# A change to a kernel

A Trainium2 kernel in raw Bass. Each change is traced through the code before it is run; then its result is given, and at the end why.

## The inputs

From the reference program:

~~~python
D_MODEL = 1024
BATCH = 1
SEQ = 256
DEPTH = 1
ML_HEADS = 4
ML_DQK = 128
ML_DV = 128
ML_W = ML_HEADS * ML_DQK
ML_CHUNK = 64
ML_CONV = 4
NSA_QH = 8
NSA_KVH = 2
NSA_DH = 64
NSA_GROUP = NSA_QH // NSA_KVH
NSA_W = NSA_QH * NSA_DH
NSA_KV_W = NSA_KVH * NSA_DH
CMP_BLOCK = 32
CMP_STRIDE = 16
CMP_HIDDEN = 256
SEL_BLOCK = 64
SEL_TOPN = 8
SEL_FORCE_BONUS = 1e4
WINDOW = 512
Q_BLOCK = 128
MEM_LEN = 256
MEM_HEADS = 4
MEM_DH = 128
MEM_W = MEM_HEADS * MEM_DH
N_EXPERTS = 32
TOP_K = 4
D_FF = D_MODEL
SWIGLU_ALPHA = 1.702
SWIGLU_LIMIT = 7.0
MOE_BLOCK = 256
N_BRANCH = 3
ROPE_THETA = 10000.0
EPS = 1e-6
NEG = -1e30
IN_SPLITS = (ML_W, ML_W, ML_HEADS * ML_DV, ML_HEADS * ML_DV, ML_HEADS, ML_HEADS,
             NSA_W, NSA_KV_W, NSA_KV_W, NSA_KV_W, NSA_KV_W, NSA_KV_W, NSA_KV_W, NSA_QH * 3,
             MEM_W, N_BRANCH * D_MODEL)
D_IN = sum(IN_SPLITS)
kernel_name = "hybrid_mlstm_nsa_memxattn_moe_block"
~~~

The reference program's inputs, by name, type and shape:

~~~text
x: float32 [1, 256, 1024]
mem: float32 [1, 256, 1024]
g_mix: float32 [1, 1024]
w_in: float32 [1, 1024, 6944]
ml_conv_w: float32 [1, 4, 1024]
ml_conv_b: float32 [1, 1024]
ml_b_i: float32 [1, 4]
ml_b_f: float32 [1, 4]
ml_g_out: float32 [1, 4, 128]
nsa_g_q: float32 [1, 64]
nsa_g_k: float32 [1, 3, 64]
cmp_pos_k: float32 [1, 32, 64]
cmp_w1_k: float32 [1, 32, 64, 256]
cmp_b1_k: float32 [1, 256]
cmp_w2_k: float32 [1, 256, 64]
cmp_pos_v: float32 [1, 32, 64]
cmp_w1_v: float32 [1, 32, 64, 256]
cmp_b1_v: float32 [1, 256]
cmp_w2_v: float32 [1, 256, 64]
g_mem: float32 [1, 1024]
w_mem_kv: float32 [1, 1024, 1024]
mem_g_q: float32 [1, 128]
mem_g_k: float32 [1, 128]
w_br_ml: float32 [1, 512, 1024]
w_br_nsa: float32 [1, 512, 1024]
w_br_mem: float32 [1, 512, 1024]
w_out: float32 [1, 1024, 1024]
g_ffn: float32 [1, 1024]
w_router: float32 [1, 1024, 32]
b_router: float32 [1, 32]
w_gu: float32 [1, 32, 1024, 2048]
b_gu: float32 [1, 32, 2048]
w_down: float32 [1, 32, 1024, 1024]
b_down: float32 [1, 32, 1024]
~~~

## The kernel

This version passes the check below. Parts that the changes do not touch are left out, as marked.

~~~python
from contextlib import ExitStack
import numpy as np
import concourse.bass as bass
from concourse import mybir
F32 = mybir.dt.float32
I32 = mybir.dt.int32
ALU = mybir.AluOpType
ACT = mybir.ActivationFunctionType
AX = mybir.AxisListType
P = 128
D = 1024
SEQ = 256
NT = SEQ // P
KT = D // P
# ... lines 15 to 19 left out
NCMP = (SEQ - CMP_BLOCK) // CMP_STRIDE + 1
CONV = 4
NE, TOPK = 32, 4
SLOT_TOK = 32
ITEMS = NE + SEQ * TOPK // SLOT_TOK
PAIRS = ITEMS // 2
PAD_AT = 27
PINNED = 3
SEATS = [0, 1, 2, 16, 8, 24, 12, 20, 28, 4, 22, 26, 6, 30, 10, 18, 14, 3, 27, 5, 11, 19, 13, 21, 29, 23, 7, 25, 9, 15, 17, 31]
assert sorted(SEATS) == list(range(NE)) and SEATS[:PINNED] == list(range(PINNED))
AT_PACK, AT_LAST, AT_TURN = NE, NE + PAIRS, NE + PAIRS + 1
# ... lines 31 to 33 left out
UNSEL = -4096.0
# ... lines 35 to 76 left out
TAIL = ["lT", "lg", "rank", "items", "count", "first", "rT", "it", "itw"]
BANK, TURN = {}, {}
for n, name in enumerate(JOBS + X1 + TAIL):
    if n < len(JOBS):
        BANK[name] = n % NB
    elif name == "wo11":
# ... lines 83 to 89 stand in the diff
def const_table():
    parts, at = {}, 0
    cols = []
    def add(name, a):
        nonlocal at
        full = np.zeros((P, a.shape[1]), np.float32)
        full[:a.shape[0]] = a
        parts[name] = (at, a.shape[1])
        at += a.shape[1]
        cols.append(full)
    p = np.arange(P)
    add("iota", np.tile(np.arange(ITEMS, dtype=np.float32), (P, 1)))
    add("pack", np.tile(np.float32(NE) ** np.arange(2, dtype=np.float32), (P, 1)))
    n = np.arange(NE)
    later = [m > PAD_AT for m in range(NE + 1)]
    add("later", np.tile(np.array(later[:NE] + later[1:], np.float32), (P, 1)))
    add("seat", np.tile(np.array(SEATS, np.float32), (P, 1)))
    add("seen", (p[:, None] - NE).astype(np.float32))
    add("nhalf", np.full((P, 1), -0.5, np.float32))
    add("full", np.tile(np.arange(SLOT_TOK, SEQ, SLOT_TOK, dtype=np.float32), (P, 1)))
    add("sum32", np.tile(np.eye(32, dtype=np.float32), (4, 1)))
    add("gap", np.zeros((P, 384 + SLOT_TOK - 192 - at), np.float32))
    key = ((NE - 1 - n) / NE + np.where(n < PINNED, 1 << (15 - np.minimum(n, PINNED)), 0)).astype(np.float32)
    add("key", np.tile(key, (P, 1)))
    add("strict", (p[:, None] < p[None, :]).astype(np.float32))
    causal = np.where(p[None, :] > p[:, None], np.float32(NEG), np.float32(0)).astype(np.float32)
    add("mask256", np.concatenate([np.zeros((P, P), np.float32), causal], 1))
    add("upper", (p[:, None] <= p[None, :]).astype(np.float32))
    ends = np.arange(NCMP) * CMP_STRIDE + CMP_BLOCK - 1
    ok = np.stack([ends[None, :] <= (p + P * i)[:, None] for i in range(NT)], 1)
    add("cmp01", ok.astype(np.float32).reshape(P, -1))
    add("cmpadd", np.where(ok, np.float32(0), np.float32(NEG)).astype(np.float32).reshape(P, -1))
    add("sum4", np.tile(np.eye(32, dtype=np.float32), (4, 1)))
    half = DH // 2
    inv = np.power(10000.0, (-np.arange(half, dtype=np.float32) / np.float32(half)).astype(np.float64))
    inv = inv.astype(np.float32)
    def rope(pos):
        ang = (pos.astype(np.float32)[:, None] * inv[None, :]).astype(np.float64)
        return np.cos(ang).astype(np.float32), np.sin(ang).astype(np.float32)
    for i in range(NT):
        c, s = rope(p + P * i)
        add(f"cos{i}", c)
        add(f"sin{i}", s)
    c, s = rope(np.tile(ends, KVH))
    add("cosc", c)
    add("sinc", s)
    add("mhalf", np.full((P, 8), -0.5, np.float32))
    add("ident", np.eye(P, dtype=np.float32))
    add("slots", np.tile(np.arange(SLOT_TOK, dtype=np.float32), (P, 2)))
    add("ones", np.ones((P, P), np.float32))
    return np.concatenate(cols, 1), parts
CONST, CPART = const_table()
FIRST = CPART["mhalf"][0], CPART["slots"][0]
LATE = CPART["mask256"][0]
KEPT = CPART["ident"][0] - LATE
VROWS = 92
LOOP_SP = 2176
SLOT_LAST = LOOP_SP + 11 * SLOT
SLOT_ODD_LAST = 11
def hybrid_layer(nc, A, const, out):
    with ExitStack() as ctx:
# ... lines 151 to 153 left out
        def S(name):
            if name not in sems:
                sems[name] = ctx.enter_context(nc.semaphore(name))
            return sems[name]
        pieces = [("sp_", 3712), (None, 512), ("uT", 2048), ("ring", NSLOT * SLOT), ("qk", 2048), ("vo", 2056),
                  ("cp", 8 * (SEQ + 3)), ("nqr", 1024), ("nkv", NT * 512), ("bg1", 2048), ("bg0", 2048), ("x_sb", 2048), ("mT", 2048),
# ... lines 160 to 163 left out
        pieces += [(None, spare), ("cst", CONST.shape[1] - LATE), ("gcol", KT)]
        mem = sb("mem", P, sum(n for _, n in pieces))
        where, a = {}, 0
        for name, n in pieces:
            where[name] = mem[:, a:a + n]
            a += n
        sp_, qk, vo, mT, cp, nqr, bg0, bg1 = [where[x] for x in ("sp_", "qk", "vo", "mT", "cp", "nqr", "bg0", "bg1")]
        kcv, vcol, bcg, cst, gcol = [where[x] for x in ("kcv", "vcol", "bcg", "cst", "gcol")]
        st = sb("st", P, 160)
        qk = qk.rearrange("p (j t) -> p j t", j=8)
        ring = where["ring"].rearrange("p (s n) -> p s n", n=SLOT)
        slots_at = [LOOP_SP + SLOT * (n + 1) for n in range(10)] + [LOOP_SP, SLOT_LAST]
        slot = [mem[:, a:a + SLOT] for a in slots_at]
        uT = where["uT"].rearrange("p (k t) -> p k t", k=KT)
        x_sb = where["x_sb"].rearrange("p (i d) -> p i d", i=NT)
        nkv = where["nkv"].rearrange("p (i n) -> p i n", i=NT)
        gsb = where["gsb"].rearrange("p (i n) -> p i n", i=NT)
        wr = where["wr"].rearrange("p (k n) -> p k n", k=KT)
        bif = where["bif"][0:4, :]
        late = sp_[:, 192:192 + LATE]
        route = sp_[:, 1232:2176]
# ... lines 185 to 188 left out
        idx = sb("idx", 1, AT_TURN + 1, dt=I32)
        banks = [ctx.enter_context(nc.psum_tensor(f"bank{i}", [P, 512], F32)) for i in range(NB)]
# ... lines 191 to 193 left out
        def C(name):
            a, n = CPART[name]
            return late[:, a:a + n] if a < LATE else cst[:, a - LATE:a - LATE + n]
        def bank(job):
            return banks[BANK[job]]
# ... lines 199 to 202 left out
        def was_read(eng, job):
            eng.wait_ge(bank_free[BANK[job]], TURN[job] + 1)
        def mid(ap, n):
            return ap.unsqueeze(1).to_broadcast([ap.shape[0], n, ap.shape[1]])
        def last(ap, n):
            return ap.unsqueeze(2).to_broadcast([ap.shape[0], ap.shape[1], n])
        ident = C("ident")
        ones = C("ones")
# ... lines 211 to 217 left out
        x1T = [a.rearrange("p (k t) -> p k t", t=SEQ) for a in (mq[:, 0:512], sp_[:, 640:1152], sc[:, 1024:2048])]
# ... lines 219 to 249 left out
        gws = sp_[:, 1312:1312 + SEQ]
# ... lines 251 to 263 left out
        Gm = sp_[:, 0:128].rearrange("p (i g n) -> p i g n", i=NT, g=2)
        STs = sp_[:, 128:384]
        xgT, xg_next = [sp_[:, 384 + 512 * n:896 + 512 * n].rearrange("p (c n) -> p c n", c=KT) for n in range(2)]
# ... lines 267 to 269 left out
        y_sb = mq[:, 0:1024]
        brow = [mq[:, 1024 + 512 * row:1536 + 512 * row] for row in range(2)]
        brow_in = (S("brow_even"), S("brow_odd"))
        lg = route[:, 0:64].rearrange("p (i e) -> p i e", i=NT)
        top = route[:, 64:80].rearrange("p (i e) -> p i e", i=NT)
        sel = route[:, 80:144].rearrange("p (i e) -> p i e", i=NT)
# ... lines 276 to 281 stand in the diff
        nit = route[0:32, 276:277]
        place = route[0:32, 282:283]
        seat = route[0:32, 284:285]
        Eit = sp_[0:32, 128:128 + ITEMS]
        Ait = route[0:32, 352:352 + ITEMS]
        cntc = route[0:32, 416:416 + SEQ // SLOT_TOK - 1]
        over = route[0:32, 456:456 + NE]
        Hs = route[0:32, 488:488 + NE]
        AA = route[0:32, 520:521 + 2 * NE]
        pairs = route[0:32, 936:937]
        half, whole = route[0:32, 932:933], route[0:32, 934:935]
        pad = route[0:32, 940:941]
        starts = route[0:32, 616:616 + 2 * NE]
        picked = route[0:32, 680:680 + 2 * NE].rearrange("p (a n) -> p a n", a=2)
        ends = route[0:32, 746:748]
        first, end = ends[:, 0:1], ends[:, 1:2]
        before = route[0:1, 752:752 + NE]
        nlast = route[0:1, 786:787]
        packs = route[0:1, 792:792 + ITEMS].rearrange("p (j g) -> p j g", g=2)
        packed = route[0:1, 856:856 + PAIRS]
        squares = sp_[:, 1152:2176]
        ACC = [[banks[2 * i + h] for h in range(2)] for i in range(NT)]
        BG, BX, BH = banks[4], banks[5], [banks[6], banks[7]]
# ... lines 305 to 309 left out
        def slot_no(q, odd):
            return q if not odd else NSLOT + q if q < 4 else 6 + q
        def load_chunk(sp, e, q, odd):
# ... lines 313 to 316 left out
            n_slot = slot_no(q, odd)
# ... lines 318 to 331 left out
        def _(sp):
            sp.dma_start(cst[:, FIRST[0] - LATE:FIRST[1] - LATE], const[:, FIRST[0]:FIRST[1]]).then_inc(S("first_in"), 16)
# ... lines 334 to 353 left out
            for n, (name, _) in enumerate(CHUNKS):
# ... lines 355 to 373 left out
                if n == 1:
# ... lines 375 to 378 left out
                    sp.dma_start(gcol, A["g_ffn"][0].rearrange("(p c) -> p c", c=KT)).then_inc(S("gcol_in"), 16)
# ... lines 380 to 400 left out
            for e in range(2):
                sp.dma_start(strips(brow[e]), b_gu[e:e + 1, :].rearrange("o (s n) -> (o s) n", s=4)).then_inc(brow_in[e], 16)
            sp.dma_start(late, const[:, 0:LATE]).then_inc(S("late_in"), 16)
            sp.dma_start(b_r, A["b_router"][0].partition_broadcast(P)).then_inc(S("late_in"), 16)
            for g in range(4):
                sp.dma_start(b_dn[32 * g:32 * g + 32, :], A["b_down"][0][:, 512 * (g % 2):512 * (g % 2) + 512]).then_inc(S("bdn_in"), 16)
# ... lines 407 to 416 left out
            def load_round(f, ahead, odd, final=False):
                for q in range(4):
                    sp.wait_ge(S("gu_done"), f * 4 + (q + 1))
                    load_chunk(sp, ahead, q, not odd)
                    if q == 2:
                        sp.wait_ge(S("brow_used"), f + 1)
                        sp.dma_start(strips(brow[not odd]),
                                     (b_gu[ahead:ahead + 1, :] if final is None else b_gu[bass.ds(ahead, 1), :]
                                      ).rearrange("o (s n) -> (o s) n", s=4)).then_inc(brow_in[not odd], 16)
                for q in (4, 5):
# ... lines 427 to 432 left out
                    else:
                        load_chunk(sp, ahead, q, not odd)
            def ordered_round(n, odd, final=False):
                turn = sp.value_load(idx[0:1, bass.ds(n, 1)], min_val=0, max_val=NE * ITEMS - 1)
                load_round(sp.snap(sp.to_reg(turn >> 5)), sp.snap(sp.to_reg(turn & 31)), odd, final)
            sp.wait_ge(S("first_turn"), 1)
            load_round(sp.value_load(idx[0:1, AT_TURN:], min_val=0, max_val=SEQ // SLOT_TOK - 1), PINNED - 1, True, final=None)
# ... lines 440 to 449 left out
        def _(pool):
            powers = [0]
            def power(ap, half="mhalf"):
                powers[0] += 1
                pool.wait_ge(S("mean_ready"), powers[0])
                nc.gpsimd.tensor_tensor(ap, ap, C(half)[0:ap.shape[0], 0:ap.shape[1]], ALU.pow).then_inc(S("rstd_done"), 1)
            pool.wait_ge(S("first_in"), 16)
# ... lines 457 to 473 left out
        def _(pe):
            at = [0]
# ... lines 476 to 481 left out
            def done(mm, job):
                mm.then_inc(bank_full[BANK[job]], 1)
# ... lines 484 to 506 left out
            pe.wait_ge(S("first_in"), 16)
# ... lines 508 to 705 left out
            def nsa_scores(h0):
# ... lines 707 to 713 left out
                for br in range(2):
                    for u in two:
                        mm = nc.tensor.matmul(late[u][:, 256 * br:256 * br + 256], qT[rows[u], j, P:SEQ],
                                              kT[rows[u], 2 * br + g, :], start=True, stop=True)
                        if br == 1:
                            done(mm, f"sA{h0 + u}")
# ... lines 720 to 723 left out
                for i in range(NT):
                    o = 256 + NCMP * i
                    for u in two:
                        mm = nc.tensor.matmul(early[u][:, o:o + NCMP], qT[rows[u], j, P * i:P * i + P],
                                              kcT[rows[u], NCMP * g:NCMP * g + NCMP], start=True, stop=True)
                        if i == NT - 1:
                            done(mm, f"sB{h0 + u}")
# ... lines 731 to 738 left out
            def nsa_out(h):
# ... lines 740 to 745 left out
                pair = (h - 1, h)
                o = [b[DH * (hh % 2):DH * (hh % 2) + DH, :] for hh in pair]
                t = [PTn[hh % 2] for hh in pair]
# ... lines 749 to 756 left out
                done(mm, f"nv{h // 2}")
# ... lines 758 to 769 left out
            def filler(job, half):
# ... lines 771 to 781 left out
                if half == 1:
                    done(mm, job)
# ... lines 784 to 791 left out
            for hh in range(2):
                for j in range(2):
# ... lines 794 to 801 left out
                    done(mm, job)
            mg = tiles(mergedT)
            def wo(hh, i):
# ... lines 805 to 809 left out
                done(mm, f"wo{hh}{i}")
# ... lines 811 to 823 left out
            for k in range(KT):
# ... lines 825 to 828 left out
                mm = nc.tensor.matmul(b[32 * g:32 * g + 32, 0:SEQ], wr[:, k, :], a, start=k < 4, stop=k >= 4)
            done(mm, "lT")
# ... lines 831 to 833 left out
            for i in range(NT):
                mm = nc.tensor.matmul(b[:, NE * i:NE * i + NE], lTs[:, P * i:P * i + P], C("sum32"), start=True, stop=True)
            done(mm, "lg")
            for name in ("pn00", "pn01", "pn10", "pn11", "wo00", "wo01", "wo10", "wo11"):
                was_read(pe, name)
            def gather_part(b, c, o, g):
                n = g.shape[2]
                for t in range(NT):
                    mm = nc.tensor.matmul(b[:, o:o + n], x2[:, t, P * c:P * c + P], g[:, t], start=t == 0, stop=t == NT - 1)
                return mm
            def bias(n, row):
                for s in range(4):
                    p = 32 * s
                    mm = nc.tensor.matmul(BH[n][p:p + 32, :], ones[p:p + 1, 0:32], brow[row][p:p + 1, :],
                                          start=False, stop=False, skip_group_check=True)
                mm.then_inc(S("brow_used"), 1)
            def trunk_turns(n_slot):
                return TRUNK_TURNS[n_slot] if n_slot < NSLOT else 0
            def landed(q, e, odd):
                n_slot = slot_no(q, odd)
                pe.wait_ge(w_full[n_slot], e * 8 + (8 if odd else 16 * (trunk_turns(n_slot) + 1)))
                return slot[n_slot]
            def up(q, e, n, odd):
                w = landed(q, e, odd).rearrange("p (c n) -> p c n", c=2)
                for c in range(2):
                    k = 2 * q + c
                    if k == 5:
                        pe.wait_ge(brow_in[odd], e * 8 + (8 if odd else 16))
                    for s in range(4):
                        mm = nc.tensor.matmul(BH[n][32 * s:32 * s + 32, :], xgT[:, k, 32 * n:32 * n + 32],
                                              w[:, c, 512 * s:512 * s + 512], start=k == 0, stop=k == KT - 1,
                                              skip_group_check=True)
                mm.then_inc(S("gu_done"), 1)
# ... lines 867 to 869 left out
            def add_b_down():
                for g in range(4):
                    nc.tensor.matmul(ACC[g // 2][g % 2][:, :], wTs[32 * g:32 * g + 32, 0:P], b_dn[32 * g:32 * g + 32, :],
                                     start=False, stop=False, skip_group_check=True)
            def warm(b, n, a=cst[:, KEPT:KEPT + 320]):
                for _ in range(n):
                    nc.tensor.matmul(b[:, 0:a.shape[1]], ident, a, start=True, stop=True, skip_group_check=True)
            for i, hh in ((0, 0), (0, 1), (1, 0)):
                keep_x1(i, hh)
            pe.wait_ge(S("sel_ready"), 1)
# ... lines 880 to 894 stand in the diff
            done(mm, "items")
            b = begin("count")
            key = C("key")[0:1, :]
            for i in range(NT):
                nc.tensor.matmul(b[0:NE, 0:NE], ones[:, 0:NE], sel[:, i, :], start=i == 0, stop=False)
            nc.tensor.matmul(b[0:NE, 0:NE], ones[0:1, 0:NE], key, start=False, stop=True)
            for i in range(NT):
                nc.tensor.matmul(b[0:NE, 32:33], sel[:, i, :], ones[:, 0:1], start=i == 0, stop=False)
            done(nc.tensor.matmul(b[0:NE, 32:33], key, ones[0:1, 0:1], start=False, stop=True), "count")
# ... lines 904 to 915 stand in the diff
            pe.wait_ge(S("wts_ready"), 1)
            for g in range(4):
                nc.tensor.matmul(b[32 * g:32 * g + 32, 256:384], w_it[:, g // 2, 0:NE], ident, start=True, stop=True)
# ... lines 919 to 925 stand in the diff
            for i in range(NT):
                o = ITEMS * i
                nc.tensor.matmul(b[:, o:o + ITEMS], rTs[:, P * i:P * i + P], Eit, start=True, stop=False)
# ... lines 929 to 938 stand in the diff
                    mm = nc.tensor.matmul(b[:, ITEMS * i:ITEMS * i + ITEMS], wTs[0:NE, P * i:P * i + P], Eit,
# ... lines 940 to 950 stand in the diff
                        mm = nc.tensor.matmul(ACC[t][hh][:, :], STs[:, P * t:P * t + P],
                                              y_sb[:, 512 * hh:512 * hh + 512], start=False, stop=False, skip_group_check=True)
                mm.then_inc(S("scattered"), 1)
            def last_down():
                down(0, NE - 1, 1)
                w = landed(5, NE - 1, 1).rearrange("p (r n) -> p r n", r=4)
                for r in range(4):
# ... lines 958 to 960 left out
                    for hh in range(2):
                        mm = nc.tensor.matmul(BG[64 * hh + 32 * two:64 * hh + 32 * two + 32, :], actT[:, o:o + 32],
# ... lines 963 to 970 left out
            def right_scatter(pairs):
                pe.wait_ge(S("y_evac"), pairs * 2)
# ... lines 973 to 979 left out
            def turn_weights(j):
                pe.wait_ge(S("Gw_ready"), j + 1)
                for t in range(NT):
                    mm = nc.tensor.transpose(BX[:, 256 + P * t:256 + P * t + P], Gw[:, t].rearrange("p g n -> p (g n)"), ident)
                mm.then_inc(S("st_full"), 1)
            def down(d, e, odd):
                w = landed(4 + d, e, odd).rearrange("p (r n) -> p r n", r=4)
                for r in range(4):
                    o, two = 32 * (4 * d + r), r % 2
                    for hh in range(2):
                        mm = nc.tensor.matmul(BG[64 * hh + 32 * two:64 * hh + 32 * two + 32, :], actT[:, o:o + 32],
                                              w[:, r, 512 * hh:512 * hh + 512],
                                              start=d == 0 and r < 2, stop=d == 1 and r >= 2, skip_group_check=True)
                mm.then_inc(S("down_done"), 1)
            def both_down(e, odd):
                for d in range(2):
                    down(d, e, odd)
            def either(seat_no, work):
                with pe.If((seat_no & 1) > 0):
# ... lines 999 to 1051 stand in the diff
            pe.wait_ge(S("st_evac"), last_pair + 1)
            left_scatter()
            pe.wait_ge(S("act_turned"), last_pair * 2 + 2)
            last_down()
            warm(BH[0], 1, x2[:, 0, 0:128])
            right_scatter(last_pair + 1)
        @block.scalar
        def _(act):
# ... lines 1060 to 1093 left out
            for n in range(4):
                copy(f"qk{n}", pre[:, 2 * n:2 * n + 2, 3:3 + SEQ],
# ... lines 1096 to 1100 left out
            copy("gw", gws, bank("gw")[:, 0:SEQ])
# ... lines 1102 to 1110 left out
            nc.scalar.activation(r_B, r_B, ACT.Ln, bias=1.0).then_inc(S("act_rows"), 1)
            def mem_exp(h):
# ... lines 1113 to 1115 left out
                for i in range(NT):
                    ins = nc.scalar.activation(Pm[h % 2][:, i, :], bank(f"ms{h}")[:, 256 * i:256 * i + 256], ACT.Exp,
                                               bias=st[:, 32 + 2 * h + i:33 + 2 * h + i],
# ... lines 1119 to 1185 left out
            for n, job in enumerate(("hkT", "hvT")):
                arrived(act, job)
                for f in range(2):
                    s = bank(job)[:, 32 * f:32 * f + 30]
                    col = vcol[:, 56 + 2 * n + f:57 + 2 * n + f]
                    nc.scalar.activation(hid[:, n, f, :], s, ACT.Identity, bias=col)
                    ins = nc.scalar.activation(hsg[:, n, f, :], s, ACT.Sigmoid, bias=col)
# ... lines 1193 to 1200 left out
            def nsa_exp(h):
# ... lines 1202 to 1205 left out
                for a, n, c in segs:
                    ins = nc.scalar.activation(s[:, a:a + n], s[:, a:a + n], ACT.Exp, bias=st[:, o + c:o + c + 1],
# ... lines 1208 to 1252 left out
            nc.scalar.activation(rTs, bank("rT")[0:NE, 0:256], ACT.Copy).then_inc(S("ranks_turned"), 1)
# ... lines 1254 to 1257 left out
            def results(i, n, last=False):
# ... lines 1259 to 1262 left out
                ins.then_inc(S("y_evac"), 1)
            def weights(j):
                act.wait_ge(S("st_full"), j + 1)
                nc.scalar.activation(STs, BX[:, 256:512], ACT.Copy).then_inc(S("st_evac"), 1)
            def pair(j, first=False):
                if not first:
                    results(j * 2 - 1, 1)
                gates(j * 2)
                results(j * 2, 0)
                weights(j)
                gates(j * 2 + 1)
# ... lines 1274 to 1287 left out
        def _(dve):
            V = nc.vector
            counts = {}
            def step(ins, name="dve"):
                counts[name] = counts.get(name, 0) + 1
                ins.then_inc(S(name), 1)
                dve.wait_ge(S(name), counts[name])
# ... lines 1295 to 1405 left out
            for i in range(NT):
# ... lines 1407 to 1411 left out
                step(rope([sq], q, C(f"cos{i}"), C(f"sin{i}"), QH), "q_roped" if i == NT - 1 else "dve")
            arrived(dve, "mo1")
            was_read(dve, "mP3")
            for h in range(NH_ML):
# ... lines 1416 to 1426 left out
                V.tensor_tensor(w[:, 0:P], w[:, 0:P], C("upper"), ALU.mult)
                step(V.tensor_tensor(w[:, 256:384], w[:, 256:384], C("upper"), ALU.mult), "wd_ready")
# ... lines 1429 to 1436 left out
            for i in range(NT):
                ins = V.tensor_tensor(hml[:, i], num[:, :, i, 0:P], last(st[:, 152 + 4 * i:156 + 4 * i], P), ALU.mult)
# ... lines 1439 to 1441 left out
            step(V.tensor_reduce(st[:, 111:119], sp_[:, 0:1024].rearrange("p (a e) -> p a e", e=P), AX.X, ALU.add))
            rstd(st[:, 111:119], st[:, 111:119], DH_ML)
            step(V.tensor_tensor(hv, hv, last(st[:, 111:119], P), ALU.mult))
# ... lines 1445 to 1450 left out
            for n in range(2):
                for g in range(2):
                    src = k2[:, n, g, :]
                    src = bass.AP(src.tensor, src.offset, [list(src.ap[0]), [2, 16], [16, NCMP]])
                    pos = last(vcol[:, 60 + 16 * n:76 + 16 * n], NCMP)
                    step(V.tensor_tensor(blk[:, n, :, NCMP * g:NCMP * g + NCMP], src, pos, ALU.add), "blk_ready")
            for i in range(NT):
                was_read(dve, f"nkv{i}")
                for br in range(2):
# ... lines 1460 to 1464 left out
                    ins = rope([kr[:, i, br, :, u, :] for u in range(2)], k, C(f"cos{i}"), C(f"sin{i}"), KVH)
# ... lines 1466 to 1475 left out
            step(rope([kcn[0:30, DH * u:DH * u + DH].unsqueeze(1) for u in range(2)], kn, C("cosc"), C("sinc"), 1), "kc_roped")
            def merge(name, gates, first, parts=range(4)):
                for n in parts:
# ... lines 1479 to 1481 left out
                    if first:
# ... lines 1483 to 1486 left out
            def nsa_mask(h):
# ... lines 1488 to 1494 left out
                step_read(V.tensor_tensor(s1, bank(f"sA{h}")[:, :].rearrange("p (b m) -> p b m", b=2),
                                          mid(C("mask256"), 2), ALU.add), f"sA{h}")
                arrived(dve, f"sB{h}")
                V.tensor_tensor(s0, bank(f"sB{h}")[:, 0:256].rearrange("p (b m) -> p b m", b=2),
                                mid(C("mask256")[:, P:256], 2), ALU.add)
                step_read(V.tensor_tensor(sc_, bank(f"sB{h}")[:, 256:286], C("cmpadd"), ALU.add), f"sB{h}")
                V.tensor_reduce(st[:, o + 4:o + 6], s1, AX.X, ALU.max)
                V.tensor_reduce(st[:, o + 1:o + 3], s0, AX.X, ALU.max)
                step(V.tensor_reduce(st[:, o:o + 6].rearrange("p (i b) -> p i b", i=2)[:, :, 0],
                                     sc_.rearrange("p (i n) -> p i n", i=2), AX.X, ALU.max))
                step(V.tensor_scalar(st[:, o:o + 6], st[:, o:o + 6], -1.0, None, ALU.mult), "nsa_nmax")
            def nsa_weights(h):
# ... lines 1507 to 1509 left out
                step(V.tensor_tensor(sc_, sc_, C("cmp01"), ALU.mult))
                c3 = st[:, o:o + 6].rearrange("p (i b) -> p i b", i=2)
                step(V.tensor_reduce(c3[:, :, 0], sc_.rearrange("p (i n) -> p i n", i=2), AX.X, ALU.add))
# ... lines 1513 to 1518 left out
                V.tensor_tensor(s1, s1, last(st[:, o + 4:o + 6], 256), ALU.mult)
                V.tensor_tensor(s0, s0, last(st[:, o + 1:o + 3], P), ALU.mult)
                step(V.tensor_tensor(sc2, sc2, c3[:, :, 0].unsqueeze(2).to_broadcast([P, 2, NCMP]), ALU.mult), "nsaP")
# ... lines 1522 to 1547 left out
            for h in range(2):
# ... lines 1549 to 1552 left out
                for i in range(NT):
                    job = f"xT{i}{h}"
                    arrived(dve, job)
                    for dst, k, n in ((x1T[0], 0, 2), (x1T[1], 2, 2)) if h == 0 else ((x1T[2], 4, 4),):
                        ins = V.tensor_tensor(dst[:, :, P * i:P * i + P],
                                              bank(job)[:, P * (k % 4):P * (k % 4 + n)].rearrange("p (k t) -> p k t", k=n),
                                              last(vcol[:, 92 + k:92 + k + n], P), ALU.mult)
# ... lines 1560 to 1571 left out
            for i in range(NT):
                V.tensor_scalar(sel[:, i, :], lg[:, i, :], top[:, i, TOPK - 1:TOPK], None, ALU.is_gt)
                ins = V.tensor_scalar(eqv[:, i, :], lg[:, i, :], top[:, i, TOPK - 1:TOPK], None, ALU.is_equal)
            step(ins, "cmp_ready")
            step(V.tensor_reduce(ngt, sel, AX.X, ALU.add))
            for i in range(NT):
                ins = V.tensor_tensor_scan(cum[:, i, :], ones[:, 0:NE], eqv[:, i, :], ngt[:, i:i + 1], ALU.mult, ALU.add)
            step(ins)
            for i in range(NT):
                ins = V.scalar_tensor_tensor(out=cum[:, i, :], in0=cum[:, i, :], scalar=float(TOPK), in1=eqv[:, i, :],
                                             op0=ALU.is_le, op1=ALU.mult)
            step(ins)
            step(V.tensor_tensor(sel, sel, cum, ALU.add), "sel_ready")
            dve.wait_ge(S("lg_exp"), 1)
            wts = w_it[:, :, 0:NE]
            step(V.tensor_tensor(wts, lg, sel, ALU.mult))
            step(V.tensor_reduce(st[:, 122:124], wts, AX.X, ALU.add))
            step(V.reciprocal(st[:, 122:124], st[:, 122:124]))
# ... lines 1590 to 1614 stand in the diff
            step_read(V.tensor_scalar(over, cb[0:NE, 0:NE], cb[0:NE, 32:33], None, ALU.is_gt), "count")
            step(V.tensor_reduce(place, over, AX.X, ALU.add))
            n32 = C("iota")[0:NE, 0:NE]
            step(V.scalar_tensor_tensor(out=over, in0=n32, scalar=place, in1=C("seat")[0:NE, :], op0=ALU.is_equal, op1=ALU.mult))
            step(V.tensor_reduce(seat, over, AX.X, ALU.add))
            V.tensor_scalar(Hs, n32, seat, None, ALU.is_equal)
            V.tensor_scalar(AA[:, 0:NE], n32, seat, None, ALU.is_gt)
            step(V.tensor_scalar(AA[:, NE:2 * NE], n32, seat, None, ALU.is_ge), "seats_ready")
            arrived(dve, "first")
            total = bank("first")[0:NE, 2 * NE:2 * NE + 1]
# ... lines 1625 to 1628 left out
            step(V.scalar_tensor_tensor(out=starts, in0=C("later")[0:NE, :], scalar=pad, in1=bank("first")[0:NE, 0:2 * NE],
                                        op0=ALU.min, op1=ALU.add))
            step_read(V.scalar_tensor_tensor(out=before[:, 0:NE - 1], in0=starts[0:1, 0:NE - 1], scalar=float(NE),
                                             in1=bank("first")[0:1, 97:96 + NE], op0=ALU.mult, op1=ALU.add), "first")
            step(V.tensor_copy(idx[0:1, 0:NE - 1], before[:, 0:NE - 1]), "order_ready")
            V.tensor_scalar(nlast, pairs[0:1, :], -1.0, None, ALU.add)
            step(V.tensor_tensor(picked, starts.rearrange("p (a n) -> p a n", a=2), mid(Hs, 2), ALU.mult))
            step(V.tensor_reduce(ends, picked, AX.X, ALU.add))
            k = C("iota")[0:NE, 0:ITEMS]
            step(V.tensor_scalar(Eit, k, first, None, ALU.is_ge))
            V.tensor_scalar(Ait, k, first, -float(SLOT_TOK), ALU.subtract, ALU.mult)
# ... lines 1640 to 1646 stand in the diff
                return table[:, :, bass.ds(j * 2, 2)].unsqueeze(3).to_broadcast([P, NT, 2, n])
            def slots(n):
                return C("slots")[:, 0:n].unsqueeze(1).unsqueeze(1).to_broadcast([P, NT, 2, n])
            def onehot(j):
                V.tensor_tensor(Gm, slots(32), of_pair(rank_it, j, 32), ALU.is_equal).then_inc(S("G_ready"), 1)
            def weighted(j):
# ... lines 1653 to 1659 stand in the diff
            step_read(V.scalar_tensor_tensor(out=packed[:, 1:], in0=seat_row[:, 0:PAIRS - 1, 1], scalar=float(NE * NE),
                                             in1=packed[:, 1:], op0=ALU.mult, op1=ALU.add), "it")
            step(V.tensor_copy(idx[0:1, AT_PACK:AT_PACK + PAIRS], packed), "idx_ready")
            def go_live(half):
                V.tensor_copy(xgT[:, 4 * half:4 * half + 4, :], xg_next[:, 4 * half:4 * half + 4, :]).then_inc(S("x_live"), 1)
            def activate(i, n, live=False):
                dve.wait_ge(S("gu_done"), i * 4 + 4)
                h = BH[n][:, :].rearrange("p (f two) -> p f two", two=2)
# ... lines 1668 to 1675 left out
                dve.wait_ge(S("gs_done"), i + 1)
                V.scalar_tensor_tensor(out=ar.rearrange("p (r f) -> p f r", r=8), in0=u.rearrange("p (f r) -> p f r", r=8), scalar=1.0,
                                       in1=g.rearrange("p (f r) -> p f r", r=8), op0=ALU.add, op1=ALU.mult).then_inc(S("act_ready"), 1)
                dve.wait_ge(S("act_ready"), i + 1)
                V.transpose(actT, ar).then_inc(S("act_turned"), 1)
            def pair(j, first=False, final=False):
# ... lines 1682 to 1688 stand in the diff
                weighted(j)
                if not final:
                    dve.wait_ge(S("g_evac"), j + 1)
                    dve.wait_ge(S("gu_done"), j * 8 + 6)
                    go_live(0)
                activate(j * 2 + 1, 1, live=not final)
            last_pair = dve.value_load(idx[0:1, AT_LAST:AT_LAST + 1], min_val=NE // 2 - 1, max_val=PAIRS - 1)
# ... lines 1696 to 1705 stand in the diff
            pair(last_pair, final=True)
            dve.wait_ge(S("down_done"), last_pair * 4 + 4)
            V.tensor_copy(y_sb[0:64, 512:1024], BG[64:P, :]).then_inc(S("last_y"), 1)
            for i in range(NT):
                dve.wait_ge(S("sum_ready"), 2 * i + 1)
                V.tensor_copy(x2[:, i, 0:512], ACC[i][0][:, :]).then_inc(S("left_out"), 1)
# ... lines 1712 to 1715 left out
def kernel(**inputs):
# ... lines 1717 to 1720 left out
    for name in _INS:
        a = np.ascontiguousarray(inputs[name])
# ... lines 1723 to 1726 left out
    out = nc.dram_tensor("out", (1, SEQ, D), F32, kind="ExternalOutput").ap()
# ... lines 1728 to 1730 left out
~~~

## The check

Each version is built for the chip and then run in the instruction-level simulator with its race detector on. The run must end, and the outputs must be finite and agree with the reference within bounds. A version can fail by a data race, a semaphore race, a deadlock, NaN or inf, wrong values, a read of memory that it has not written, or a refusal by the build. The simulator fills memory that was never written with NaN and refuses most reads of bytes that still belong to an earlier tile. The race detector takes semaphore waits and drains, with what follows from them, as order. Queue order serves between TensorE's matmuls and transposes, except in the row-tile case below; on another engine it does not order a compute instruction's write after an earlier compute instruction's read, whatever the distance. It also counts as data races, when nothing orders them, two engines on one PSUM bank and 32-partition quadrant, reads included; two matmuls from different row tiles of one tiling mode into one bank and quadrant; and two Pool instructions in which different Q7 cores both read or both write the same 16 partitions, the cores being counted from each operand's start partition. A wait on an engine's compute instruction covers its earlier compute instructions. Most reads of SBUF or PSUM bytes last written under another tensor's name are refused, padding included.

## Change 1, to the kernel above

~~~diff
--- before.py
+++ after.py
@@ -83,7 +83,7 @@
         BANK[name] = 0
     else:
         BANK[name] = {"xT00": 5, "xT10": 6, "xT01": 7, "xT11": 4, "lT": 5, "lg": 6, "rank": 5, "items": 5, "count": 7,
-                      "first": 7, "rT": 7, "it": 5, "itw": 4}[name]
+                      "first": 7, "rT": 7, "it": 5, "itw": 5}[name]
     TURN[name] = sum(BANK[other] == BANK[name] for other in list(BANK)[:-1])
 JOBS += X1 + TAIL
 assert len(BANK) == len(JOBS)
@@ -276,6 +276,8 @@
         eqv = route[:, 144:208].rearrange("p (i e) -> p i e", i=NT)
         cum = route[:, 208:272].rearrange("p (i e) -> p i e", i=NT)
         ngt = route[:, 272:274]
+        over_first, second = route[:, 292:293], route[:, 294:296]
+        turns, turn = route[0:1, 300:300 + SEQ // SLOT_TOK - 1], route[0:1, 308:309]
         wTs = mq[:, 0:256]
         rTs = mq[0:NE, 256:512]
         b_dn = mq[:, 512:1024]
@@ -880,15 +882,19 @@
             b = begin("rank")
             nc.tensor.matmul(b[:, 0:NE], C("strict"), sel[:, 0, :], start=True, stop=True)
             nc.tensor.matmul(b[:, NE:2 * NE], ones, sel[:, 0, :], start=True, stop=False)
-            done(nc.tensor.matmul(b[:, NE:2 * NE], C("strict"), sel[:, 1, :], start=False, stop=True), "rank")
+            nc.tensor.matmul(b[:, NE:2 * NE], C("strict"), sel[:, 1, :], start=False, stop=True)
+            for i in range(NT):
+                mm = nc.tensor.matmul(b[:, 2 * NE:2 * NE + 1], ones, sel[:, i, 0:1], start=i == 0, stop=i == NT - 1)
+            done(mm, "rank")
             keep_x1(1, 1).then_inc(S("x1_kept"), 1)
-            def left_gather(h):
+            def first_gather(h):
                 for c in range(4 * h, 4 * h + 4):
-                    mm = gather_part(BG, c, 32 * c, Gm[:, :, 0, :])
-                mm.then_inc(S("left_full"), 1)
+                    mm = gather_part(BG, c, 64 * c, Gm.rearrange("p i g n -> p i (g n)"))
+                mm.then_inc(S("x_full"), 1)
+            warm(BH[1], 1)
             pe.wait_ge(S("x2_ready"), 2)
-            pe.wait_ge(S("G_left"), 2)
-            left_gather(0)
+            pe.wait_ge(S("G_ready"), 1)
+            first_gather(0)
             b = begin("items")
             for i in range(NT):
                 mm = nc.tensor.matmul(b[0:NE, 0:1], sel[:, i, :], ones[:, 0:1], start=i == 0, stop=i == NT - 1)
@@ -904,12 +910,12 @@
             was_read(pe, "lg")
             pe.wait_ge(S("x_live"), 1)
             up(0, 0, 0, 0)
-            up(1, 0, 0, 0)
             pe.wait_ge(S("seats_ready"), 1)
             b = begin("first")
             nc.tensor.matmul(b[0:1, 96:96 + NE], C("seen")[0:NE, :], Hs, start=True, stop=True)
             done(nc.tensor.matmul(b[0:NE, 0:2 * NE + 1], nit.to_broadcast([NE, NE]), AA, start=True, stop=True), "first")
-            left_gather(1)
+            first_gather(1)
+            up(1, 0, 0, 0)
             b = begin("rT")
             for i in range(NT):
                 nc.tensor.transpose(b[0:NE, P * i:P * i + P], rank_it[:, i, 0:NE], ident)
@@ -919,7 +925,6 @@
             done(nc.tensor.matmul(b[0:NE, 384:512], w_it[:, 1, 0:NE], ident, start=True, stop=True), "rT")
             pe.wait_ge(S("x_live"), 2)
             up(2, 0, 0, 0)
-            bias(0, 0)
             pe.wait_ge(S("ranks_turned"), 1)
             pe.wait_ge(S("items_ready"), 1)
             b = begin("it")
@@ -929,10 +934,10 @@
                 nc.tensor.matmul(b[:, o:o + ITEMS], ones[0:NE, :], Ait, start=False, stop=True)
             mm = nc.tensor.matmul(b[0:1, 2 * ITEMS:3 * ITEMS], seat, Eit, start=True, stop=True)
             done(mm, "it")
+            was_read(pe, "rT")
+            warm(BH[1], 1)
+            bias(0, 0)
             up(3, 0, 0, 0)
-            was_read(pe, "rT")
-            pe.wait_ge(S("bdn_in"), 16 * 4)
-            add_b_down()
             def item_weights():
                 b = begin("itw")
                 for i in range(NT):
@@ -940,11 +945,14 @@
                                           start=True, stop=True)
                 done(mm, "itw")
                 assert at[0] == len(JOBS)
+            def gather_half(h):
+                for c in range(4 * h, 4 * h + 4):
+                    mm = gather_part(BX, c, 64 * c, Gm.rearrange("p i g n -> p i (g n)"))
+                return mm
             def gather(j):
                 pe.wait_ge(S("G_ready"), j + 1)
-                for c in range(KT):
-                    mm = gather_part(BX, c, 64 * c, Gm.rearrange("p i g n -> p i (g n)"))
-                mm.then_inc(S("g_full"), 1)
+                gather_half(0)
+                gather_half(1).then_inc(S("g_full"), 1)
             def scatter():
                 for t in range(NT):
                     for hh in range(2):
@@ -999,53 +1007,66 @@
                     work(1)
                 with pe.Else():
                     work(0)
-            def pair(j, first=False):
+            def two_up(e, n):
+                def work(odd):
+                    up(0, e, n, odd)
+                    up(1, e, n, odd)
+                either(e, work)
+            def third_up(e, n):
+                def work(odd):
+                    up(2, e, n, odd)
+                    bias(n, odd)
+                either(e, work)
+            def experts(j):
                 pack = pe.value_load(idx[0:1, bass.ds(j + AT_PACK, 1)], min_val=0, max_val=NE ** 3 - 1)
-                left, right, before = pack & 31, (pack >> 5) & 31, pack >> 10
+                return pack & 31, (pack >> 5) & 31, pack >> 10
+            def first_pair():
+                right = experts(0)[1]
+                either(right, lambda odd: up(0, right, 1, odd))
+                item_weights()
+                pe.wait_ge(S("bdn_in"), 16 * 4)
+                add_b_down()
+                pe.wait_ge(S("act_turned"), 1)
+                both_down(0, 0)
+                def second_up(odd):
+                    pe.wait_ge(brow_in[odd], 16)
+                    bias(1, odd)
+                    up(1, right, 1, odd)
+                either(right, second_up)
+                was_read(pe, "itw")
+                pe.wait_ge(S("G_ready"), 2)
+                gather_half(0)
+                either(right, lambda odd: up(2, right, 1, odd))
+                gather_half(1).then_inc(S("g_full"), 1)
+                either(right, lambda odd: up(3, right, 1, odd))
+                pe.wait_ge(S("g_evac"), 1)
+                turn_weights(0)
+            def pair(j):
+                left, right, before = experts(j)
                 i = j * 2
-                def two_up(e, n):
-                    def work(odd):
-                        up(0, e, n, odd)
-                        up(1, e, n, odd)
-                    either(e, work)
-                def third_up(e, n):
-                    def work(odd):
-                        up(2, e, n, odd)
-                        bias(n, odd)
-                    either(e, work)
-                if not first:
-                    pe.wait_ge(S("x_live"), j * 2 + 1)
-                    two_up(left, 0)
-                    pe.wait_ge(S("act_turned"), i)
-                    pe.wait_ge(S("y_evac"), i - 1)
-                    either(before, lambda odd: down(0, before, odd))
-                    pe.wait_ge(S("x_live"), j * 2 + 2)
-                    third_up(left, 0)
-                    either(before, lambda odd: down(1, before, odd))
-                    either(left, lambda odd: up(3, left, 0, odd))
-                if not first:
-                    pe.wait_ge(S("st_evac"), j)
-                    gather(j + 1)
-                    pe.wait_ge(S("y_evac"), i)
-                    scatter()
+                pe.wait_ge(S("x_live"), j * 2 + 1)
+                two_up(left, 0)
+                pe.wait_ge(S("act_turned"), i)
+                pe.wait_ge(S("y_evac"), i - 1)
+                either(before, lambda odd: down(0, before, odd))
+                pe.wait_ge(S("x_live"), j * 2 + 2)
+                third_up(left, 0)
+                either(before, lambda odd: down(1, before, odd))
+                either(left, lambda odd: up(3, left, 0, odd))
+                pe.wait_ge(S("st_evac"), j)
+                gather(j + 1)
+                pe.wait_ge(S("y_evac"), i)
+                scatter()
                 pe.wait_ge(S("act_turned"), i + 1)
                 either(left, lambda odd: both_down(left, odd))
-                if first:
-                    pe.wait_ge(S("x_right"), 1)
                 two_up(right, 1)
-                if first:
-                    gather(j + 1)
                 pe.wait_ge(S("g_evac"), j + 1)
                 turn_weights(j)
                 third_up(right, 1)
                 either(right, lambda odd: up(3, right, 1, odd))
-            item_weights()
-            was_read(pe, "it")
-            gather(0)
-            was_read(pe, "itw")
             pe.wait_ge(S("idx_ready"), 1)
             last_pair = pe.value_load(idx[0:1, AT_LAST:AT_LAST + 1], min_val=NE // 2 - 1, max_val=PAIRS - 1)
-            pair(0, first=True)
+            first_pair()
             with pe.Fori(1, last_pair + 1) as j:
                 pair(j)
             pe.wait_ge(S("y_evac"), last_pair * 2 + 1)
@@ -1590,25 +1611,34 @@
             V.memset(AA[:, 2 * NE:], 1.0)
             arrived(dve, "rank")
             rk, ranks = rank_it[:, :, 0:NE], bank("rank")[:, 0:64].rearrange("p (i e) -> p i e", i=2)
-            for i in range(NT):
-                V.scalar_tensor_tensor(out=Gm[:, i, 0, :], in0=C("slots")[:, 0:SLOT_TOK], scalar=bank("rank")[:, NE * i:NE * i + 1],
-                                       in1=sel[:, i, 0:1].to_broadcast([P, SLOT_TOK]), op0=ALU.is_equal, op1=ALU.mult
-                                       ).then_inc(S("G_left"), 1)
+            held = bank("rank")[:, 2 * NE:2 * NE + 1]
+            V.tensor_scalar(over_first, held, float(SLOT_TOK), UNSEL, ALU.is_gt, ALU.mult)
+            V.tensor_scalar(turns, C("full")[0:1, :], held[0:1, :], None, ALU.is_lt)
             step_read(V.scalar_tensor_tensor(out=rk, in0=ranks, scalar=-UNSEL, in1=sel, op0=ALU.add, op1=ALU.mult), "rank")
-            V.tensor_scalar(rk, rk, UNSEL, None, ALU.add)
+            step(V.tensor_scalar(rk, rk, UNSEL, None, ALU.add))
+            step(V.tensor_scalar(second, rk[:, :, 1], over_first, float(SLOT_TOK), ALU.add, ALU.add))
+            places = C("iota")[:, 0:2 * SLOT_TOK]
+            for i in range(NT):
+                ins = V.tensor_scalar(Gm[:, i].rearrange("p g n -> p (g n)"), places, rk[:, i, 0:1], None, ALU.is_equal)
+            step(ins)
+            for i in range(NT):
+                g = Gm[:, i].rearrange("p g n -> p (g n)")
+                ins = V.scalar_tensor_tensor(out=g, in0=places, scalar=second[:, i:i + 1], in1=g, op0=ALU.is_equal, op1=ALU.add)
+            ins.then_inc(S("G_ready"), 1)
+            step(V.tensor_reduce(turn, turns, AX.X, ALU.add))
+            step(V.tensor_copy(idx[0:1, AT_TURN:], turn), "first_turn")
             step(V.tensor_tensor(wts, wts, last(st[:, 122:124], NE), ALU.mult), "wts_ready")
             def gathered(dst, b, g, sem):
                 n = dst.shape[2]
                 V.tensor_tensor(dst, b.rearrange("p (c n) -> p c n", n=n), last(g, n), ALU.mult).then_inc(sem, 1)
             dve.wait_ge(S("gcol_in"), 16)
-            def left_in(h):
-                dve.wait_ge(S("left_full"), h + 1)
-                gathered(xgT[:, 4 * h:4 * h + 4, 0:32], BG[:, 128 * h:128 * h + 128], gcol[:, 4 * h:4 * h + 4], S("x_live"))
-            left_in(0)
+            def first_in(h):
+                dve.wait_ge(S("x_full"), h + 1)
+                gathered(xgT[:, 4 * h:4 * h + 4, :], BG[:, 256 * h:256 * h + 256], gcol[:, 4 * h:4 * h + 4], S("x_live"))
+            first_in(0)
             arrived(dve, "items")
             step_read(V.tensor_scalar(cntc, C("full")[0:NE, :], bank("items")[0:NE, 0:1], None, ALU.is_lt), "items")
             step(V.tensor_reduce(nit, cntc, AX.X, ALU.add))
-            step(V.tensor_copy(idx[0:1, AT_TURN:], nit[0:1, :]), "first_turn")
             V.tensor_scalar(nit, nit, 1.0, None, ALU.add)
             arrived(dve, "count")
             cb = bank("count")
@@ -1640,7 +1670,7 @@
             step(V.scalar_tensor_tensor(out=Eit, in0=k, scalar=end, in1=Eit, op0=ALU.is_lt, op1=ALU.mult))
             V.tensor_copy(idx[0:1, AT_LAST:AT_LAST + 1], nlast)
             step(V.tensor_tensor(Ait, Ait, Eit, ALU.mult), "items_ready")
-            left_in(1)
+            first_in(1)
             arrived(dve, "it")
             step(V.tensor_copy(rank_it[:, :, 0:ITEMS], bank("it")[:, 0:2 * ITEMS].rearrange("p (i k) -> p i k", i=2)))
             def of_pair(table, j, n):
@@ -1653,7 +1683,7 @@
                 V.tensor_tensor(Gw, slots(64), of_pair(rank_it, j, 64), ALU.is_equal).then_inc(S("Gw_made"), 1)
                 dve.wait_ge(S("Gw_made"), j + 1)
                 V.tensor_tensor(Gw, Gw, of_pair(w_it, j, 64), ALU.mult).then_inc(S("Gw_ready"), 1)
-            onehot(0)
+            onehot(1)
             seat_row = bank("it")[0:1, 2 * ITEMS:3 * ITEMS].rearrange("p (j g) -> p j g", g=2)
             step(V.tensor_tensor(packs, seat_row, mid(C("pack")[0:1, :], PAIRS), ALU.mult))
             step(V.tensor_reduce(packed, packs, AX.X, ALU.add))
@@ -1682,7 +1712,7 @@
                 if not first:
                     activate(j * 2, 0)
                     dve.wait_ge(S("st_full"), j)
-                dve.wait_ge(S("g_full"), j + 2)
+                dve.wait_ge(S("g_full"), j + 1)
                 gathered(xg_next, BX[:, :], gcol, S("g_evac"))
                 if not final:
                     onehot(j + 2)
@@ -1696,10 +1726,6 @@
             activate(0, 0)
             arrived(dve, "itw")
             step_read(V.tensor_copy(w_it[:, :, :], bank("itw")[:, 0:2 * ITEMS].rearrange("p (i k) -> p i k", i=2)), "itw")
-            dve.wait_ge(S("g_full"), 1)
-            V.tensor_tensor(xgT[:, :, 32:64], BX[:, :].rearrange("p (c n) -> p c n", c=KT)[:, :, 32:64], last(gcol, 32),
-                            ALU.mult).then_inc(S("x_right"), 1)
-            onehot(1)
             pair(0, first=True)
             with dve.Fori(1, last_pair) as j:
                 pair(j)
~~~

### Trace

1. Hunks in order.
 - BANK: `"itw"` moves from bank 4 to bank 5; TURN is recomputed.
 - Views: `over_first` is route 292, `second` 294:296, `turns` 300:307, `turn` 308.
 - PE rank: one more group in column 64. `left_gather` becomes `first_gather` (64 columns per chunk, into BG, semaphore `x_full`), plus a warm on BH[1]. The wait moves from `G_left` to `G_ready`.
 - PE: `up(1, ...)` moves behind `first_gather(1)`; `bias(0, 0)` moves behind a warm and `was_read(pe, "rT")`; `add_b_down` moves into `first_pair`.
 - PE: `gather` is split in halves, `first_pair` is new, and `pair` loses its `first` branches.
 - DVE: Gm is built for 64 places; `turn` goes to idx early; `first_in` writes whole 64-wide chunks of xgT.
 - DVE: `onehot(0)` becomes `onehot(1)`, the `g_full` wait drops from j+2 to j+1, and the `x_right` block is gone.

2. Bank move. `"it"` and `"itw"` share bank 5, which is BX. `item_weights()` begins after `it`. DVE reads `it` in the rank_it copy, the packs product and the packed step, the last a `step_read(..., "it")`. `begin` is in lines left out; its wait cannot be quoted. PE waits for `idx_ready` before `first_pair`, and that increment follows the `step_read` on "it", so the reuse is ordered. The first BX gather comes after `was_read(pe, "itw")`. This closes.

3. New route views. Neighbours are `ngt` 272:274, `nit` 276, `place` 282, `seat` 284 and `Ait` from 352. 292:309 meets none of them. `gws` is sp_ 1312:1568, which is route 80:336, but `sel` (80:144) already sits over it, so it is dead by the routing stage. `turns` has 7 columns, and so has "full" (32 to 224). No overlap.

4. Rank column. `held` is `ones` transposed times `sel[:, i, 0:1]`, with i=0 starting and i=1 stopping, so column 64 holds expert 0's count on every partition. The start clears the bits of the bank, but the groups in columns 0:64 have ended, so no later add meets a cleared bit. Their data stay.

5. Does Gm hold the right rows? Places 0..63 are compared with `rk[:, i, 0]`, the rank of the token in expert 0, or a value near -4096 when unselected. With a count of 20, `over_first` is 0 and `second` is expert 1's rank + 32, so ranks 0..31 fill places 32..63. With a count of 40, `over_first` is -4096 and expert 0's own ranks 32..39 fill places 32..39. "iota" has ITEMS = 32 + 1024/32 = 64 columns. Gm is sp_ 0:128, while Eit starts at 128. The contents are right, and both steps between dependent instructions wait.

6. Where does `first_in` write? xgT is `sp_[:, 384:896]`, eight chunks of 64. `first_in(0)` writes `xgT[:, 0:4, :]`, which is sp_ 384:640 on 128 partitions. The old form wrote only the lower 32 columns of each chunk: 384:416, 448:480, 512:544, 576:608.
 What else lives in 384:640? `late = sp_[:, 192:192 + LATE]` holds constants. Adding const_table: iota 64, pack 2 (66), later 64 (130), seat 32 (162), seen 1, nhalf 1 (164), full 7 (171), sum32 32 (203). The gap is 384 + 32 - 192 - 203 = 21, so `key` begins at 224 and ends at 256; strict takes 256:384, and mask256 is at 384, so LATE = 384. In sp_, key is 416:448 and strict is 448:576.

7. So key occupies exactly the upper half of chunk 0, which the old left-only write skipped. The new write covers it. Who reads key, and when? PE, in the "count" job: `key = C("key")[0:1, :]`, then `matmul(b[0:NE, 0:NE], ones[0:1, 0:NE], key, ...)` and `matmul(b[0:NE, 32:33], key, ones[0:1, 0:1], ...)`. C returns the view in `late` because 224 < 384. const_table and the count block are not changed by the diff.

8. Order between the two. PE: `first_gather(0)` increments `x_full` to 1, then come the items matmuls, `done(mm, "items")`, `begin("count")`, and the matmuls that read key. DVE: `first_in(0)` does `dve.wait_ge(S("x_full"), 1)` and writes 384:640, and only afterwards runs `arrived(dve, "items")` and `arrived(dve, "count")`.
 Is the write held until the count matmuls end? The only PE event it awaits is `x_full` 1, which is before them. Its other wait is `gcol_in`, a DMA. Does PE hold the read until after the write? The first such wait is `pe.wait_ge(S("x_live"), 1)`, behind count. `begin("count")` concerns bank 7, whose previous reader belongs to xT01, not to `first_in`. A DVE write and a PE read of sp_ 416:448 on partition 0 are therefore unordered. Even if some hidden wait placed the write first, key would hold gathered activations and the seat order would be nonsense.

9. strict in 448:576: its last reads are the rank matmuls, and DVE passed `arrived(dve, "rank")` before this write. That part is ordered. The other late tables (iota to sum32) end at sp_ 395; sum32 covers 363:395, was read by the "lg" matmuls, and its upper columns were already overwritten by the old write. "full" is at 356:363, below 384. Only key is hit.

10. BG reuse. `first_gather(1)` writes BG columns 256:512 while `first_in(0)` reads 0:256, in the same bank and quadrants. PE waits `x_live` 1 before it, and that is raised by the BG read. Ordered. `both_down(0, 0)` restarts BG after `act_turned` 1, past `first_in(1)`.

11. Gm reuse. `onehot(1)` follows `first_in(1)`, which waited `x_full` 2, so PE has read Gm. `G_ready` is then 2, as `first_pair` wants. Middle trip j=3: PE `gather(4)` wants 5, and onehot(4) from DVE trip 2 supplies 5. `g_full` after it is 4, and DVE pair 3 waits j+1 = 4. The last pair has gather(last+1), wanting `G_ready` last+2, supplied by trip last-1 through onehot(last+1). Counts agree; no deadlock is seen.

12. `gu_done` order: 0,1,2,3 for item 0, then up 0,1,2,3 for the right seat, matching the waits i*4+4. The brow wait in `second_up` comes before `bias`, with value 16 for odd or even; for an even right (expert 0), e*8+16 = 16, and for odd (expert 1) 8+8 = 16. Fine.

13. Weighing. The semaphores, the banks and the new one-hot hold. The widened `gathered(xgT[:, 4 * h:4 * h + 4, :], ...)` at h = 0 writes over the key constants while the count matmuls still have to read them, with no wait either way, on every schedule. Wrong values would come second. The forecast is a data race between VectorE and TensorE on sp_ columns 416:448.

Verdict before the run: it fails with a data race (chance of passing: 4 in 100).

### Result

The version failed with a data race.

~~~text
RaceCondition: Single-core race (core 0)
WRITE(mem) without proper synchronization with prior op READ(mem) which is PE instruction #909, but this WRITE is only synchronized with PE instructions through #901.
Prior Instruction I-1789 :  PE Matmult out=[dt.float32@bank7_set+32:[[512, 32], [1, 1]]] in=[dt.float32@mem_set+51520:[[51656, 1], [1, 1]], dt.float32@mem_set+416:[[51656, 1], [1, 32]]] start_tensor_calc=False stop_tensor_calc=True tile_size=(32, 32) tile_position=(0, 0)  update:S[bank_full7]++1
Current Instruction I-3830 : DVE TensorTensor wait:S[x_full]>=1 out=[dt.float32@mem_set+384:[[51656, 128], [1, 256]]] in=[dt.float32@bank4_set:[[512, 128], [1, 256]], dt.float32@mem_set+51648:[[51656, 128], [1, 4], [0, 64]]] op=AluOpType.mult  update:S[x_live]++1
~~~

## Trying a fix

Steps 7 and 8 found this. The message's write at mem+384, 256 wide, behind `x_full` 1 is `first_in(0)`; the read at mem+416, 32 wide, raising `bank_full7` is the last "count" matmul on `key`. The write must wait for "count".

~~~diff
--- before.py
+++ after.py
@@ -1636,5 +1636,4 @@
                 dve.wait_ge(S("x_full"), h + 1)
                 gathered(xgT[:, 4 * h:4 * h + 4, :], BG[:, 256 * h:256 * h + 256], gcol[:, 4 * h:4 * h + 4], S("x_live"))
-            first_in(0)
             arrived(dve, "items")
             step_read(V.tensor_scalar(cntc, C("full")[0:NE, :], bank("items")[0:NE, 0:1], None, ALU.is_lt), "items")
@@ -1642,4 +1641,5 @@
             V.tensor_scalar(nit, nit, 1.0, None, ALU.add)
             arrived(dve, "count")
+            first_in(0)
             cb = bank("count")
             step_read(V.tensor_scalar(over, cb[0:NE, 0:NE], cb[0:NE, 32:33], None, ALU.is_gt), "count")
~~~

`arrived(dve, "count")` waits for the last reader of `key`, so both its matmuls end before the 64-wide write. TensorE reaches "count" before its wait on `x_live` 1, so no cycle arises, and `first_gather(1)` still follows that wait. The increment order of `x_live` stays. What remains is a hidden race in the widened buffers or the reordered first pair, whose left-out readers cannot be recounted. Chance of passing: 85 in 100.

The patched version failed with a data race.

~~~text
RaceCondition: Single-core race (core 0)
WRITE(mem) without proper synchronization with prior op READ(mem) which is PE instruction #1043, but this WRITE is only synchronized with PE instructions through #1042.
Prior Instruction I-2071 :  PE Matmult wait:S[Gw_ready]>=1 out=[dt.float32@bank5_set+256:[[512, 128], [1, 128]]] in=[dt.float32@mem_set+51328:[[51656, 128], [1, 128]], dt.float32@mem_set+1664:[[51656, 128], [1, 128]]] start_tensor_calc=True stop_tensor_calc=True is_transpose=True tile_size=(128, 128) tile_position=(0, 0) 
[cut]
~~~

### A second try, on top of the first

The first fault is gone; another that it hid now shows. The prior read, I-2071 on mem+1664, is `turn_weights(0)` transposing the t=0 half of `Gw` after `Gw_ready` 1. It is PE #1043; the write, whose own line is cut, is ordered only through #1042, by the printed order the last matmul of `up(3, right, 1, odd)`, raising `gu_done` to 8. `activate(1, 1)` waits for that 8 without `st_full`, so its scratch, in left-out lines, likely overlaps `Gw`. ScalarE's `gates(1)` is unlikely, since it follows `weights(0)`, which waits for `st_full` 1. The change put `turn_weights(0)` behind `up(3)`; in `pair` it precedes it. The repair tried here puts both transposes before `gu_done` 8. Moving them in `first_pair` restores the order of `pair`; no other printed place has the slip.

~~~diff
--- before.py
+++ after.py
@@ -1039,7 +1039,7 @@
                 either(right, lambda odd: up(2, right, 1, odd))
                 gather_half(1).then_inc(S("g_full"), 1)
-                either(right, lambda odd: up(3, right, 1, odd))
                 pe.wait_ge(S("g_evac"), 1)
                 turn_weights(0)
+                either(right, lambda odd: up(3, right, 1, odd))
             def pair(j):
                 left, right, before = experts(j)
~~~

Both transposes now precede the matmul that raises `gu_done` to 8, so the wait in `activate(1, 1)` covers them. No cycle arises: VectorE raises `g_evac` 1 after `g_full` 1, and `weighted(0)` raises `Gw_ready` 1 before VectorE waits for `gu_done` 6, already raised by then. Every count stays. The remaining risk is a further hidden fault in the loop or in values. Chance of passing: 85 in 100.

The patched version passed the check.

The run bears out both orders: with the two patches together the version passes, though it was not run on a chip. They cure both races. `first_in(0)` no longer overlaps the items and count work, and `up(3)` of the right seat now waits for `g_evac` 1 and the transposes. A `st_full` 1 wait before `activate(1, 1)` would be another place. That `activate`'s scratch overlaps `Gw` was guessed at left-out lines.

## Why change 1 failed

The deciding rule is the message's: a write needs a wait covering another engine's earlier read of the same bytes. Before the change `left_in(0)` wrote only `xgT[..., 0:32]`, which skipped key, and the later `x_right` write was what covered it.

The Trainium skill's architecture page says engines run in parallel and meet only through semaphores, so a chip could read gathered activations as keys and misorder the seats. The size of that harm is not run.

The second fault falls under a companion rule: a wait on an engine's compute instruction covers that engine's earlier compute ones, not its later ones. Before the change `turn_weights(j)` stood ahead of `third_up` and the last `up` in the first pair too, so the wait for `gu_done` 8 covered the reads of `Gw` with no wait of its own. Moving the transposes behind that `up` took the cover away.

The trace in hindsight. The forecast was right, by the real cause. Steps 6 to 8 decided it, and they hold.

Step 13's "The semaphores, the banks and the new one-hot hold" is too wide: step 12 matched the `gu_done` counts to the waits, but no step asked which reads those counts had covered in the old order. The first patched run stopped at such a read, the transpose of `Gw` in `turn_weights(0)`, and the patched version, with the transposes ahead of the last `up`, passed. The failing run had stopped earlier. The lines that place `Gw` and `activate`'s scratch are not printed, so which write it was stays likely only.

To carry over. When a write into a reused buffer grows from part of each chunk to whole chunks, list what lived in the columns formerly skipped, constants included, and find the wait or drain that orders the write after their last reader on every engine that reads them, the writer's own included. When an instruction moves behind one that raises a semaphore, list the waits on that count that used to cover it.
